# A change to a kernel

A Trainium2 kernel in raw Bass. Each change is traced through the code before it is run; then its result is given, and at the end why.

## The inputs

From the reference program:

~~~python
D_MODEL = 1024
BATCH = 1
SEQ = 256
DEPTH = 2
N_MIXERS = 2
N_A = (DEPTH + 1) // 2
N_B = DEPTH // 2
D_FF = 2816
LRU_WIDTH = D_MODEL
LRU_HEADS = 16
LRU_HEAD_DIM = LRU_WIDTH // LRU_HEADS
LRU_C = 8.0
CONV_WIDTH = 4
SG_WIDTH = D_MODEL
SG_HEADS = 8
SG_HEAD_DIM = SG_WIDTH // SG_HEADS
CHUNK = 128
NORM_EPS = 1e-6
N_META = 16
ATT_HEAD_DIM = 64
ATT_HEADS = D_MODEL // ATT_HEAD_DIM
ATT_KV_HEADS = ATT_HEADS // 8
ATT_WIDTH = ATT_HEADS * ATT_HEAD_DIM
ATT_KV_WIDTH = ATT_KV_HEADS * ATT_HEAD_DIM
WINDOW = 128
ATT_BLOCK = 128
ROT_DIM = ATT_HEAD_DIM // 4
ROPE_THETA = 500000.0
M_HEADS = 4
M_V_DIM = D_MODEL // M_HEADS
M_QK_DIM = M_V_DIM // 2
M_WIDTH = M_HEADS * M_V_DIM
M_QK_WIDTH = M_HEADS * M_QK_DIM
CHUNK_2 = 64
CONV_K = 4
MIX_WIDTH = ATT_WIDTH + M_WIDTH
SPLIT_SIZES = (ATT_WIDTH, ATT_KV_WIDTH, ATT_KV_WIDTH, ATT_WIDTH,
               M_QK_WIDTH, M_QK_WIDTH, M_WIDTH, M_HEADS, M_HEADS, M_WIDTH, M_WIDTH)
IN_WIDTH = sum(SPLIT_SIZES)
EPS = 1e-6
def setup_inputs(seed=0):
    out = dict(first_inputs(seed))
    for name, value in second_inputs(seed + 1).items():
        if name != "x":
            out[name + "_2"] = value
    return out
def setup_inputs(seed=0):
    import zlib
    import numpy as np
    out = dict(_drawn_inputs(seed))
    spreads = {}
    factors = {'rec_gate_a_b': 8.0,
     'rec_gate_x_b': 8.0,
     'sg_v_norm': 3.509,
     'norm_g_2': 8.0,
     'attn_q_norm_g_2': 8.0,
     'attn_k_norm_g_2': 8.0,
     'attn_sink_2': 8.0,
     'mlstm_conv_b_2': 46.096,
     'mlstm_b_i_2': 64.0,
     'mlstm_out_norm_g_2': 8.0}
    for name, (base, spread) in spreads.items():
        noise = np.random.default_rng([zlib.crc32(name.encode()), seed]).standard_normal(out[name].shape)
        drawn = base * np.exp(spread * noise) if base else spread * noise
        out[name] = __import__('jax').numpy.asarray(drawn.astype(out[name].dtype))
    for name, factor in factors.items():
        out[name] = (out[name] * factor).astype(out[name].dtype)
    return out
~~~

## The kernel

This version passes the check below. Parts that the changes do not touch are left out, as marked.

~~~python
import numpy as np
import concourse.bass as bass
from concourse import mybir
from contextlib import ExitStack
P = 128
D = 1024
NC8 = D // P
SEQ = 256
META = 16
L = META + SEQ
FF = 2816
NF = FF // P
DEPTH = 2
KU = 4
CU = 256
# ... lines 16 to 20 left out
ATT_H, DH, M_H, QK_D = 16, 64, 4, 128
ROT = 16
M_MIN = -41.0
WORK_SLOTS = 65
AW = 3 * P
# ... lines 26 to 31 stand in the diff
C_AQ, C_KV, C_AG, C_MQK, C_MV, C_MIF, C_MO, C_MG = 0, 1024, 1280, 2304, 3328, 4352, 4360, 5384
CONST_W = dict(ident=P, tri=P, amask=AW, tmask=L, mmask=P, rot=P, swap=P, head_mean=2, cos=L, sin=L, sel=(NC8 + 1) * P)
CONST_AT = {}
# ... lines 35 to 38 left out
CONST_ALL = _at
def constants():
    c = {n: np.zeros((P, w), np.float32) for n, w in CONST_W.items()}
    i = np.arange(P)
    c["ident"][i, i] = 1
    c["tri"][:] = i[:, None] <= i[None, :]
# ... lines 45 to 48 left out
    c["tmask"][:] = NEG * hidden(2 * P + i[:, None] % TAIL, np.arange(L)[None])
    c["mmask"][:] = BIG * (i[None] < i[:, None])
    half = ROT // 2
    for h0 in (0, DH):
# ... lines 53 to 55 left out
    c["swap"][i, (i + DH) % P] = 1
    c["head_mean"][i, i // DH] = 1.0 / DH
# ... lines 58 to 60 left out
    for h0 in (0, DH):
# ... lines 62 to 64 left out
    for k in range(NC8 + 1):
        for e in range(2):
            c["sel"][2 * k + e, k * P + e * DH:k * P + (e + 1) * DH] = 1
    return np.concatenate([c[n] for n in CONST_W], 1)
PAR = {}
for _t, _rows in enumerate([
# ... lines 71 to 138 left out
def build_stack(nc: bass.Bass, consts, x, ffn1_norm, ffn1_w_in, ffn1_w_out, mix_norm, ffn2_norm, ffn2_w_in, ffn2_w_out,
# ... lines 140 to 150 left out
    with ExitStack() as ctx:
        def sb(name, shape, dt=fp32):
            return ctx.enter_context(nc.sbuf_tensor(name, shape, dt))
        def sem(name):
            return ctx.enter_context(nc.semaphore(name))
# ... lines 156 to 164 left out
        con = sb("con", [P, CONST_ALL])
        ones = sb("ones", [P, P])
# ... lines 167 to 174 left out
        work = sb("work", [P, WORK_SLOTS * L])
        pre = sb("pre", [P, 2, L + 3])
        bank = [ctx.enter_context(nc.psum_tensor(f"bank{i}", [P, 512], fp32)) for i in range(8)]
        def cst(name, rows=P):
            return con[0:rows, CONST_AT[name]:CONST_AT[name] + CONST_W[name]]
        ident, tri = cst("ident"), cst("tri")
        def pcol(name, k, rows=P):
            t, r, _ = PAR[name]
            return par[0:rows, t, r + k:r + k + 1]
        at = [0]
        def region(slots, width=L):
            o = at[0]
            at[0] += slots * width
            assert at[0] <= WORK_SLOTS * L, at[0]
            return work[:, o:o + slots * width].rearrange("p (c n) -> p c n", n=width)
        ffn_t, ffn_s, ffn_r, ffn_h = (region(2, SEQ) for _ in range(4))
        mixer_at = at[0]
        rec_t, rec_s = (work[:, o * SEQ:(o + 4) * SEQ].rearrange("p (c n) -> p c n", n=SEQ) for o in (0, 4))
        rec_y, rec_x, rec_a, rec_g = (region(NC8, SEQ) for _ in range(4))
        rec_p = region(NC8, SEQ + 3)
        blocks_a, blocks_x = region(NC8, P), region(NC8, P)
        decay = region(12, NC8)
        ws_raw, ws_t, bs_all = region(NC8, P), region(NC8, P), region(NC8, P)
        at[0] = mixer_at
        sg_u, sg_v, sg_s = (region(NC8, SEQ) for _ in range(3))
        v_tok = region(2, D)
# ... lines 201 to 228 stand in the diff
        g_x2 = cos_g
        sinks = sb("sinks", [P, DEPTH * ATT_H])
        sink_tail = sb("sink_tail", [P, 2 * DEPTH])
# ... lines 232 to 234 left out
        xrow = work[:, 0:3 * D].rearrange("p (t n) -> p t n", n=D)
        orow = work[:, 0:2 * D].rearrange("p (t n) -> p t n", n=D)
        w_loaded = [sem(f"w_loaded{i}") for i in range(RING)]
        hi_made = sem("hi_made")
        lo_made = sem("lo_made")
        unit_done = sem("unit_done")
        first_done = sem("first_done")
        tile_read = sem("tile_read")
        act_hi = sem("act_hi")
# ... lines 244 to 249 stand in the diff
        par_t, par_ready, xt_done, xt_read = sem("par_t"), sem("par_ready"), sem("xt_done"), sem("xt_read")
        sq_done, last_sq, sum_done, rms_done = sem("sq_done"), sem("last_sq"), sem("sum_done"), sem("rms_done")
        pool_ch, dch, ach = sem("pool_ch"), sem("dch"), sem("ach")
        final_new, fin_sq, fin_sum = sem("final_new"), sem("fin_sq"), sem("fin_sum")
        decay_e, decay_v = sem("decay_e"), sem("decay_v")
        conv_new, gates_mm, gates_sig, gated_in, ax_new, a2_new, mult2, mult_new = (
            sem(n) for n in ("conv_new", "gates_mm", "gates_sig", "gated_in", "ax_new", "a2_new", "mult2", "mult_new"))
        rec_gelu, rec_bx, scanned = sem("rec_gelu"), sem("rec_bx"), sem("scanned")
        sg_gelu, sg_sqs, sg_sum, sg_rms = sem("sg_gelu"), sem("sg_sqs"), sem("sg_sum"), sem("sg_rms")
        ws_tr, ws_read, vt_tr, vt_read, sg_mm, sg_read = (
            sem(n) for n in ("ws_tr", "ws_read", "vt_tr", "vt_read", "sg_mm", "sg_read"))
        cos_ready, qsq_new, qc_new, turn_mm, q_ready = (
            sem(n) for n in ("cos_ready", "qsq_new", "qc_new", "turn_mm", "q_ready"))
        rs_new, rt_mm, rt_read, k_ready, tail_new = (
            sem(n) for n in ("rs_new", "rt_mm", "rt_read", "k_ready", "tail_new"))
        kx_mm, kx_read, k_swapped = sem("kx_mm"), sem("kx_read"), sem("k_swapped")
        s_mm, s_max, s_exp, s_rec, s_prob0, s_prob = (
            sem(n) for n in ("s_mm", "s_max", "s_exp", "s_rec", "s_prob0", "s_prob"))
        s_tr, s_pt, s_pv, s_out = sem("s_tr"), sem("s_pt"), sem("s_pv"), sem("s_out")
        g_nx, g_e, g_cm, g_exp = sem("g_nx"), sem("g_e"), sem("g_cm"), sem("g_exp")
        tap0, conv2_new, qk_tanh, qk_new, mt_tr, mt_read = (
            sem(n) for n in ("tap0", "conv2_new", "qk_tanh", "qk_new", "mt_tr", "mt_read"))
        m_bc, m_qk, m_arg_new, m_exp_new, m_pt_new = (
            sem(n) for n in ("m_bc", "m_qk", "m_arg_new", "m_exp_new", "m_pt_new"))
        m_num, m_sq, m_den, m_ms, ms_read = sem("m_num"), sem("m_sq"), sem("m_den"), sem("m_ms"), sem("ms_read")
        m_diag, m_bb, m_sb, m_hm = sem("m_diag"), sem("m_bb"), sem("m_sb"), sem("m_hm")
        gate_act, ot_tr, stored = sem("gate_act"), sem("ot_tr"), sem("stored")
        ot_read = [sem(f"ot_read{g}") for g in range(4)]
# ... lines 278 to 289 left out
        SG_LOADS = 16 * (3 + 16 * DEPTH + 3)
        @block.sync
        def _(sp):
# ... lines 293 to 301 stand in the diff
            srcs = {n: a.rearrange("l (c p) -> (l c) p", p=P) for n, a in rows.items()}
            srcs["final_norm"] = final_norm.rearrange("(c p) -> c p", p=P)
            srcs["rec_conv_w"] = rec_conv_w[0].rearrange("k (c p) -> (k c) p", p=P)
# ... lines 305 to 308 left out
            def parameters():
                for n, src in srcs.items():
                    t, r, k = PAR[n]
                    sp.dma_start(par_rows[r:r + k, t, :], src).then_inc(par_loaded, 16)
                for n, src in (("attn_q_norm_g_2", attn_q_norm_g_2), ("attn_k_norm_g_2", attn_k_norm_g_2)):
                    t, r, k = PAR[n]
                    for e in range(2):
                        sp.dma_start(par_rows[r:r + k, t, e * DH:(e + 1) * DH], src).then_inc(par_loaded, 16)
            def load(U, src, wait):
                n = UNITS[U][3]
                if wait is not None:
                    sp.wait_ge(lo_made, wait)
                sp.dma_start(raw[:, U % RING, 0:n, :], src).then_inc(w_loaded[U % RING], 16)
            small = [(ws_raw[:, :, :], sg_w_s[0].rearrange("h p q -> p h q")),
                     (bs_all[:, :, :], sg_b_s[0].rearrange("(o h) p -> o h p", o=1).broadcast_to((P, NC8, P))),
                     (sinks[:, :], attn_sink_2.rearrange("(o l) h -> o (l h)", o=1).broadcast_to((P, DEPTH * ATT_H)))]
            for g, src in enumerate((mlstm_b_i_2, mlstm_b_f_2)):
                small.append((gbias[:, g * DEPTH:(g + 1) * DEPTH], src.rearrange("l h -> h l")))
            for l in range(DEPTH):
                heads = attn_sink_2[l].rearrange("(g c e) -> g e c", g=2, e=2)
                for g in range(2):
                    for e in range(2):
                        src = heads[g, e].rearrange("(c o) -> c o", o=1).broadcast_to((4, TAIL))
                        dst = sink_tail[e * DH:(e + 1) * DH, 2 * l + g:2 * l + g + 1]
                        for c in range(4):
                            small.append((dst[c * TAIL:(c + 1) * TAIL, :], src[c:c + 1, :].rearrange("c t -> t c")))
            small.append((con[:, P:CONST_ALL], consts[:, P:CONST_ALL]))
            assert 16 * len(small) == SG_LOADS
            def straight(name, first=0):
                ub, pb, npairs = PHASES[name]
                for pr in range(pb + first, pb + npairs):
                    for U, _, n in PAIRS[pr]:
                        src, l, k0, n, c0 = UNITS[U]
                        a = dram[src][l]
                        if name == "out01":
                            for dst, s_ in small[2 * (U - ub):2 * (U - ub) + 2]:
                                sp.dma_start(dst, s_).then_inc(sg_loaded, 16)
                        if name.startswith("mif"):
                            sp.wait_ge(lo_made, U - RING + 1)
                            for g in range(2):
                                sp.dma_start(raw[:, U % RING, 0:n, 32 * g:32 * g + 4],
# ... lines 350 to 354 left out
            def gate_up(name):
                ub, pb, _ = PHASES[name]
                src, l, _, _, _ = UNITS[ub]
                cols = dram[src][l].rearrange("(s k p) (f j n) -> s f j p k n", k=KU, p=P, f=2, n=CU)
                first = 1 if ub == 0 else 0
                def turn(i):
                    for j in range(4):
                        U = ub + j
                        wait = U - RING + 1 + 4 * i
                        load(U, cols[j % 2, j // 2, i], None if isinstance(i, int) and wait <= 0 else wait)
# ... lines 365 to 370 left out
            sp.wait_ge(zero_set, 1)
# ... lines 372 to 389 left out
            for g, (c0, n, ts) in enumerate(OUT_GROUPS):
                sp.wait_ge(ot_read[g], 1)
                for t in ts:
                    cols = slice(c0 * P, (c0 + n) * P)
                    sp.dma_start(out[0, t * P:(t + 1) * P, cols], orow[:, t, cols]).then_inc(stored, 16)
            sp.wait_ge(stored, 16 * 6)
# ... lines 396 to 403 left out
        def _(pe):
            mm = nc.tensor.matmul
            def unit(U, k0, n, pair, npair_off, xs, N, first, last, ready, off, tiles=2, wide_x=False,
# ... lines 407 to 410 left out
                for m in range(tiles):
# ... lines 412 to 415 left out
                    for j in range(n):
# ... lines 417 to 424 left out
                        mm(acc, wh, xh, start=first and j == 0, stop=False)
                        mm(acc, wh, xl, start=False, stop=False)
                        i_ = mm(acc, wl, xh, start=False, stop=last and j == n - 1)
# ... lines 428 to 435 left out
            def pair(pr, xs, N, ready=None, after=None, tiles=2, wide_x=False, mid=None):
                us = units_of(pr)
                for j, (U, k0, n) in enumerate(us):
# ... lines 439 to 442 left out
            def norm_sum(n, T0):
                pe.wait_ge(sq_done, n + 1)
                mm(bank[4][:, T0:L], ones[:, :], sumsq[:, T0:L], start=True, stop=False)
                pe.wait_ge(last_sq, n + 1)
                mm(bank[4][:, T0:L], ones[:, :], rms[:, T0:L], start=False, stop=True).then_inc(sum_done, 1)
            def in_phase(name, n, ready):
# ... lines 449 to 454 left out
                with pe.Fori(1, FF // CU) as i:
                    off_half[0] = 4 * i
                    for p in range(2):
                        us = units_of(pb + p)
                        for j, (U, k0, nk) in enumerate(us):
                            unit(U, k0, nk, pb + p, 0, xs, SEQ, j == 0, j == 1, None, 4 * i)
            def out_phase(name, ready, N=SEQ, after=None):
                ub, pb, npairs = PHASES[name]
                for p in range(npairs):
                    pair(pb + p, ys, N, ready=ready if p == 0 else None)
# ... lines 465 to 479 stand in the diff
                pe.wait_ge(par_loaded, 16 * 17)
                pe.wait_ge(xt_read, NC8)
                for t in range(2):
                    rows = sum(k for (tt, _, k) in PAR.values() if tt == t)
                    i_ = nc.tensor.transpose(bank[5][:, t * P:t * P + rows], par_rows[0:rows, t, :], ident[0:rows, 0:rows])
# ... lines 485 to 487 left out
            def gate_products(p):
                for c in (2 * p, 2 * p + 1):
# ... lines 490 to 492 left out
                    mm(bank[4 + c % 4][:, 0:SEQ], blocks_a[:, c, :], rec_x[:, c, :], start=True, stop=True)
                    mm(bank[4 + c % 4][:, SEQ:2 * SEQ], blocks_x[:, c, :], rec_x[:, c, :], start=True,
# ... lines 495 to 512 left out
            for p in range(4):
                pair(pb + p, xs, SEQ, ready=SPLITS["x_sg_b"] if p == 0 else None,
                     after=(lambda j: norm_sum(4, META) if j == 1 else None) if p == 0 else None)
                if p == 0:
                    pe.wait_ge(sg_loaded, SG_LOADS)
                    for c in range(NC8):
                        i_ = nc.tensor.transpose(bank[5 + c // 4][:, (c % 4) * P:(c % 4 + 1) * P], ws_raw[:, c, :], ident)
# ... lines 520 to 524 left out
            for t in range(2):
                i_ = mm(bank[4][:, t:t + 1], sumsq[:, META + t * P:META + (t + 1) * P], ones[:, 0:1], start=True, stop=True)
            i_.then_inc(sg_sum, 1)
            pe.wait_ge(ws_read, 2)
            for g in range(4):
# ... lines 530 to 532 left out
                for c in range(c0, c0 + 4):
                    i_ = nc.tensor.transpose(bank[5 + g % 3][:, (c % 4) * P:(c % 4 + 1) * P],
                                             sg_v[:, c, t * P:(t + 1) * P], ident)
                i_.then_inc(vt_tr, 1)
            pair(pb + 1, xs, SEQ)
            for c in range(NC8):
# ... lines 539 to 542 left out
                for t in range(2):
                    i_ = mm(bank[4 + c % 4][:, t * P:(t + 1) * P], v_tok[:, t, c * P:(c + 1) * P], ws_t[:, c, :],
# ... lines 545 to 553 left out
            def rows_of(g, pb):
                c0, n, ts = OUT_GROUPS[g]
                pe.wait_ge(tile_read, 2 * pb + c0 + n)
                for i, t in enumerate(ts):
                    for c in range(n):
# ... lines 559 to 564 stand in the diff
                    n = 9 * l + c
                    if c == 0:
                        pe.wait_ge(rms_done, 8 + l)
                        if l:
                            pe.wait_ge(m_hm, M_H * l)
# ... lines 570 to 576 stand in the diff
                        pe.wait_ge(q_ready, n - 1)
                    mm(bank[5 + n % 2][:, 0:L], rot_g[:, 0 if c else 1, :], qs[:, n % 2, :], start=True,
                       stop=True).then_inc(turn_mm, 1)
                def rt(step):
# ... lines 581 to 590 stand in the diff
                    pe.wait_ge(rs_new, l + 1)
                    pe.wait_ge(q_ready, 9 * (l + 1))
                    for t, (a, b) in enumerate(LT):
                        i_ = tr(bank[5][0:NR, a:b], norms[0:b - a, 3, NR * t:NR * (t + 1)], ident[0:b - a, 0:b - a])
                    i_.then_inc(rt_mm, 1)
                def kx():
                    pe.wait_ge(k_ready, l + 1)
                    mm(bank[4][:, 0:L], cst("swap"), k_att, start=True, stop=True)
                    for t, (a, b) in enumerate(LT):
                        tr(bank[5][0:b - a, t * P:(t + 1) * P], v_att[:, a:b], ident)
                    pe.wait_ge(g_exp, l + 1)
                    for t, (a, b) in enumerate(LT):
                        for w, r in enumerate((3, 5)):
                            at = 3 * P + 8 * t + 4 * w
                            i_ = tr(bank[5][0:b - a, at:at + 4], g_row[0:4, r, a:b], ident[0:4, 0:4])
                    i_.then_inc(kx_mm, 1)
                def att(v):
                    if 2 <= v <= len(ITEMS) + 1:
# ... lines 609 to 614 left out
                        for j in range(3):
                            if j == 1:
                                pe.wait_ge(s_prob, n + 1)
                            if hd is None and j == 2:
                                i_ = tr(bank[5][0:TAIL, 2 * P:3 * P], p[:, 2 * P:2 * P + TAIL], ident)
                            else:
                                i_ = tr(bank[5][:, j * P:(j + 1) * P], p[:, j * P:(j + 1) * P], ident)
                        i_.then_inc(s_tr, 1)
                    if v < len(ITEMS):
                        g, hd = ITEMS[v]
                        n = I0 + v
# ... lines 626 to 666 stand in the diff
                    pe.wait_ge(tile_read, 2 * PHASES[f"mv{l}"][1] + c + 1)
                    if n:
                        pe.wait_ge(mt_read, n)
                    for t, (a, b) in enumerate(LT):
                        i_ = tr(bank[6][0:b - a, t * P:(t + 1) * P], mv[:, c, a:b], ident)
                    i_.then_inc(mt_tr, 1)
                def ml(hd, stage):
                    n = M_H * l + hd
                    if stage == 0:
                        if hd == 0:
                            pe.wait_ge(qk_new, NC8 * (l + 1))
                            pe.wait_ge(s_max, I0 + len(ITEMS))
# ... lines 679 to 688 stand in the diff
                        pe.wait_ge(m_pt_new, n + 1)
                        if hd == 0:
                            pe.wait_ge(mt_read, NC8 * (l + 1))
                            pe.wait_ge(s_out, 10 * (l + 1))
                        else:
                            pe.wait_ge(m_hm, n)
# ... lines 695 to 714 stand in the diff
                        pe.wait_ge(m_diag, n + 1)
# ... lines 716 to 722 stand in the diff
                u = [0]
                def visits(j):
                    if l == 0 and u[0] == 1:
                        pe.wait_ge(fin_sum, 1)
                        mm(bank[4][:, 0:L], ones[:, :], sumsq[:, 0:L], start=True, stop=True).then_inc(sum_done, 1)
# ... lines 728 to 756 left out
        def _(act):
            activation = nc.scalar.activation
            chain = [0]
            def split_w(U, off=0):
# ... lines 761 to 766 left out
                nc.scalar.copy(w_hi[:, s, 0:n, :], raw[:, s, 0:n, :]).then_inc(hi_made, 1)
            def split_x(dst, k, N, src, scale=None):
                if scale is None:
                    i_ = nc.scalar.copy(xview(dst, k, N), src)
# ... lines 771 to 784 left out
            def gate_turn(pb, ub, i, first=None):
# ... lines 786 to 795 left out
                for m in range(2):
# ... lines 797 to 802 left out
                    nc.scalar.copy(dst, ffn_h[:, m, :]).then_inc(act_hi, 1)
# ... lines 804 to 824 left out
            for c in range(NC8):
                act.wait_ge(xt_read, c + 1)
# ... lines 827 to 929 left out
            for l in range(DEPTH):
                I0 = len(ITEMS) * l
                T0 = META if l == DEPTH - 1 else 0
                def turn(c):
                    n = 9 * l + c
                    src = k_att if c == 0 else q[:, c - 1, :]
# ... lines 936 to 940 left out
                    activation(qsq[:, n % 2, :], src, ACT.Square).then_inc(qsq_new, 1)
                def rt():
                    act.wait_ge(rt_mm, 2 * l + 1)
# ... lines 944 to 950 stand in the diff
                        n = I0 + v - 2
                        act.wait_ge(s_tr, n + 1)
                        if v >= 4:
                            act.wait_ge(s_pv, n - 1)
                        dst = pt[:, v % 2, :]
                        if hd is None:
                            nc.scalar.copy(dst[:, 0:2 * P], bank[5][:, 0:2 * P])
                            i_ = nc.scalar.copy(dst[0:TAIL, 2 * P:AW], bank[5][0:TAIL, 2 * P:AW])
                        else:
                            i_ = nc.scalar.copy(dst, bank[5][:, 0:AW])
                        i_.then_inc(s_pt, 1)
                    if v < len(ITEMS):
# ... lines 963 to 968 left out
                        s, pr = score[:, i, :], prob[:, i, :]
# ... lines 970 to 972 left out
                        rq = [norms[:, 3, NR * t + 2 + hd:NR * t + 3 + hd] for t in range(2)] if hd is not None else None
# ... lines 974 to 980 left out
                def silu(c):
# ... lines 982 to 984 left out
                    activation(gate_t[:, c % 2, :], qk[:, c, :], ACT.Tanh, scale=0.5).then_inc(qk_tanh, 1)
                def mvt_chunk(c):
                    act.wait_ge(mt_tr, NC8 * l + c + 1)
                    nc.scalar.copy(mvt[:, 0:2, c * P:(c + 1) * P], bank[6][:, 0:2 * P].rearrange("p (t n) -> p t n", n=P))
                    nc.scalar.copy(mvt[0:TAIL, 2, c * P:(c + 1) * P], bank[6][0:TAIL, 2 * P:3 * P]).then_inc(mt_read, 1)
                def ml(hd, stage):
                    n = M_H * l + hd
                    if stage == 0:
# ... lines 993 to 995 left out
                        def e(t, x0, x1, src):
                            a, b = LT[t]
                            return activation(m_arg[0:b - a, MOFF[t] + x0 - a:MOFF[t] + x1 - a], src, ACT.Exp, scale=-1.0,
# ... lines 999 to 1010 left out
                    if stage == 3:
# ... lines 1012 to 1014 left out
                        nc.scalar.copy(s_b, bank[5][:, 0:L]).then_inc(m_sb, 1)
# ... lines 1016 to 1029 left out
                for ph in STREAM:
                    pb = PHASES[f"{ph}{l}"][1]
                    for p in range(PHASES[f"{ph}{l}"][2]):
                        for j, (U, _, _) in enumerate(units_of(pb + p)):
# ... lines 1034 to 1043 left out
                            if j == 1:
                                T = 2 * (pb + p)
                                if ph == "mif":
                                    act.wait_ge(g_nx, l + 1)
                                    activation(g_row[0:4, 2, :], g_row[0:4, 1, :], ACT.Exp).then_inc(g_e, 1)
                                if ph == "mqk" and p == 0:
                                    act.wait_ge(g_cm, l + 1)
                                    activation(g_row[0:4, 5, :], g_row[0:4, 5, :], ACT.Exp, scale=-1.0).then_inc(g_exp, 1)
# ... lines 1052 to 1075 left out
            for g in range(2):
                act.wait_ge(ot_tr, g + 1)
                nc.scalar.copy(orow[:, g, 0:4 * P], bank[4 + g][:, :]).then_inc(ot_read[g], 1)
        @block.gpsimd
        def _(pool):
# ... lines 1081 to 1084 left out
            def link(i_):
                chain[0] += 1
                i_.then_inc(pool_ch, 1)
                pool.wait_ge(pool_ch, chain[0])
# ... lines 1089 to 1112 left out
            squares(lambda c: h[:, c, META:L], lambda c: pool.wait_ge(xt_read, c + 1), META, sq_done)
# ... lines 1114 to 1136 left out
            h_squares(5, "sg_out", META)
            pool.wait_ge(tile_read, 2 * PHASES["in12"][1])
            nc.gpsimd.memset(norms[:, :, :], 1.0)
# ... lines 1140 to 1145 stand in the diff
            gate_scale(3)
            h_squares(6, "out12", META)
            pool.wait_ge(fin_sq, 2)
# ... lines 1149 to 1156 left out
            for l in range(DEPTH):
# ... lines 1158 to 1170 left out
                def turn(c):
                    n = 9 * l + c
                    src = k_att if c == 0 else q[:, c - 1, :]
# ... lines 1174 to 1176 left out
                        if l:
                            pool.wait_ge(m_hm, M_H * l)
                    if n >= 2:
# ... lines 1180 to 1185 stand in the diff
                    TT(qk[:, c, :], qk[:, c, :], gate_t[:, c % 2, :], ADD).then_inc(qk_new, 1)
                for u in range(STREAM_UNITS):
                    for kind, n in VISITS[u]:
# ... lines 1189 to 1193 left out
        def _(dve):
            V = nc.vector
            TT, TS, STT = V.tensor_tensor, V.tensor_scalar, V.scalar_tensor_tensor
            chain = [0]
            def link(i_):
                chain[0] += 1
                i_.then_inc(dch, 1)
                dve.wait_ge(dch, chain[0])
# ... lines 1202 to 1218 left out
            def inverse(n, T0):
                dve.wait_ge(rms_done, n + 1)
                link(V.reciprocal(rstd[:, T0:L], rms[:, T0:L]))
# ... lines 1222 to 1279 left out
                            op1=ADD).then_inc(tile_read, 1)
                        if g is not None:
                            split_x(x_lo, x_hi, c, N, h[:, c, T0:L], count + c, g(c))
# ... lines 1283 to 1292 stand in the diff
                if c == 3:
                    split_w(0)
            split_w(1)
            split_w(2)
            def parameters():
                rows1 = sum(k for (t, _, k) in PAR.values() if t == 1)
                dve.wait_ge(par_t, 2)
                V.tensor_copy(par[:, 0, 16:P], bank[5][:, 16:P])
                V.tensor_copy(par[:, 1, 0:rows1], bank[5][:, P:P + rows1]).then_inc(par_ready, 1)
# ... lines 1302 to 1304 left out
            def log1p(dst, e, t0, t1, t2, part=None):
                if part in (None, 0):
                    link(TS(t0, e, 2.0, None, ADD))
                    link(V.reciprocal(t1, t0))
# ... lines 1309 to 1318 left out
            V.tensor_copy(decay[:, 11, :], decay[:, 0, :]).then_inc(decay_v, 1)
# ... lines 1320 to 1345 left out
            def scans(cs):
# ... lines 1347 to 1350 left out
                for c in cs:
                    dve.wait_ge(rec_bx, c + 1)
                    V.tensor_tensor_scan(rec_g[:, c, :], rec_a[:, c, :], rec_x[:, c, :], 0.0, MUL, ADD).then_inc(scanned, 1)
# ... lines 1354 to 1465 left out
            for l in range(DEPTH):
# ... lines 1467 to 1469 left out
                def tables():
# ... lines 1471 to 1476 left out
                    TS(rot_g[:, 0, :], cst("rot"), gq, sc, MUL, MUL)
                    TS(rot_g[:, 1, :], cst("rot"), gk, None, MUL).then_inc(cos_ready, 1)
                def gates_in(pr):
# ... lines 1480 to 1483 left out
                    TT(g_row[0:4, 3, :], b0[0:4, 0:L], rstd[0:4, :], MUL)
                    link(TT(g_row[0:4, 0, :], b0[32:36, 0:L], rstd[32:36, :], MUL))
                    TS(g_row[0:4, 3, :], g_row[0:4, 3, :], gbias[:, l:l + 1], None, ADD)
                    link(TS(g_row[0:4, 0, :], g_row[0:4, 0, :], gbias[:, DEPTH + l:DEPTH + l + 1], None, ADD))
                    V.tensor_copy(g_row[0:1, 4, 0:1], g_row[0:1, 0, 0:1]).then_inc(tile_read, 2)
                    STT(out=g_row[0:4, 1, :], in0=g_row[0:4, 0, :], scalar=-1.0, in1=g_row[0:4, 0, :], op0=MUL,
                        op1=MIN).then_inc(g_nx, 1)
                def forget_rows(part):
                    if part < 3:
                        if part == 0:
                            dve.wait_ge(g_e, l + 1)
                        log1p(g_row[0:4, 5, :], g_row[0:4, 2, :], g_row[0:4, 1, :], exp_b[0:4, :], m_b[0:4, :], part)
                        return
                    link(STT(out=g_row[0:4, 1, :], in0=g_row[0:4, 0, :], scalar=0.0, in1=g_row[0:4, 5, :], op0=MIN, op1=SUB))
                    link(V.memset(g_row[0:4, 0, :], 1.0))
                    link(V.tensor_tensor_scan(g_row[0:4, 2, :], g_row[0:4, 0, :], g_row[0:4, 1, :], 0.0, MUL, ADD))
                    link(TT(g_row[0:4, 3, :], g_row[0:4, 3, :], g_row[0:4, 2, :], SUB))
                    link(V.tensor_tensor_scan(g_row[0:4, 4, :], g_row[0:4, 3, :], g_row[0:4, 3, :], 0.0, MAX, MAX))
                    link(TT(g_row[0:4, 5, :], g_row[0:4, 2, :], g_row[0:4, 4, :], ADD))
                    TS(g_row[0:4, 5, :], g_row[0:4, 5, :], M_MIN, None, MAX).then_inc(g_cm, 1)
                def rs():
                    dve.wait_ge(turn_mm, 9 * (l + 1))
                    W = 2 * NR
                    TS(norms[:, 0, 0:W], bank[4][:, 0:W], EPS, None, ADD)
                    link(TS(norms[0:TAIL, 0, W:W + NR], bank[4][0:TAIL, W:W + NR], EPS, None, ADD))
                    rsqrt(norms[:, 3, :], norms[:, 0, :], norms[:, 1, :])
                    TS(norms[:, 2, :], norms[:, 3, :], -1.0, None, MUL).then_inc(rs_new, 1)
                def turn(c):
                    n = 9 * l + c
                    dst = k_att if c == 0 else q[:, c - 1, :]
                    dve.wait_ge(turn_mm, n + 1)
                    TT(dst, bank[5 + n % 2][:, 0:L], qc[:, n % 2, :], ADD).then_inc(q_ready, 1)
                def rt():
                    dve.wait_ge(rt_mm, 2 * l + 2)
                    TT(k_att, k_att, bank[6][:, 0:L], MUL).then_inc(k_ready, 1)
                    for g in range(2):
                        for e in range(2):
                            i_ = TT(q_tail[g * DH:(g + 1) * DH, g, e * DH:(e + 1) * DH].rearrange("p (c t) -> p c t", t=TAIL),
                                    q[e * DH:(e + 1) * DH, 4 * g:4 * g + 4, 2 * P:L],
                                    bank[7][e * DH:(e + 1) * DH, 4 * g * TAIL:4 * (g + 1) * TAIL].rearrange(
                                        "p (c t) -> p c t", t=TAIL), MUL)
# ... lines 1525 to 1532 stand in the diff
                    if v < len(ITEMS):
                        g, hd = ITEMS[v]
                        n = I0 + v
                        i = v % 2
                        s, mx, nm = score[:, i, :], att_s[:, 3 * i, :], att_s[:, 3 * i + 1, :]
# ... lines 1538 to 1540 left out
                        if hd is None:
                            link(V.tensor_tensor_reduce(s[:, 0:L], bank[4][:, 0:L], cst("tmask"), 1.0, NEG, ADD, MAX, mx[:, 0:1]))
                            TS(nm[:, 0:1], mx[:, 0:1], -1.0, neg_tail[:, 2 * l + g:2 * l + g + 1], MUL, MIN).then_inc(s_max, 1)
                        else:
                            am = cst("amask")
                            V.tensor_tensor_reduce(s[:, 0:P], bank[4][:, 0:P], am[:, 0:P], 1.0, NEG, ADD, MAX, mx[:, 0:1])
                            link(V.tensor_tensor_reduce(s[:, P:AW], bank[4][:, P:AW], am[:, P:AW], 1.0, NEG, ADD, MAX,
                                                        mx[:, 1:2]))
                            for t in range(2):
                                at = NR * t + 2 + hd
                                i_ = TS(nm[:, t:t + 1], mx[:, t:t + 1], norms[:, 2, at:at + 1],
                                        neg_sinks[:, l * ATT_H + hd:l * ATT_H + hd + 1], MUL, MIN)
                            i_.then_inc(s_max, 1)
                    if v >= 3:
                        g, hd = ITEMS[v - 3]
                        n = I0 + v - 3
                        if hd is None:
                            dve.wait_ge(s_pv, n + 1)
                            V.tensor_copy(q[:, 4 * g:4 * g + 4, 2 * P:L],
                                          bank[7][:, 0:DH].rearrange("p (c t) -> p c t", t=TAIL)).then_inc(s_out, 1)
                        elif hd % 2:
                            dve.wait_ge(s_pv, n + 1)
                            V.tensor_copy(q[:, hd // 2, 0:2 * P], bank[7][:, 0:2 * P]).then_inc(s_out, 1)
                def att_later(v):
                    if v < len(ITEMS):
# ... lines 1566 to 1568 left out
                        V.reciprocal(att_s[:, 8 + i, 0:2], att_s[:, 10 + i, 0:2]).then_inc(s_rec, 1)
# ... lines 1570 to 1572 left out
                def conv(p):
                    for k in range(1, 4):
                        for m in range(2):
# ... lines 1576 to 1579 left out
                            i_ = STT(out=qk[:, c, :], in0=pre[:, m, k:k + L], scalar=w, in1=qk[:, c, :], op0=MUL, op1=ADD)
# ... lines 1581 to 1594 left out
                def ml_later(hd, stage):
                    n = M_H * l + hd
                    small = ((slice(0, P), slice(0, 2)), (slice(0, TAIL), slice(2, 3)))
                    if stage == 0:
# ... lines 1599 to 1605 left out
                        STT(out=m_pt[0:TAIL, W01:MW], in0=bank[5][0:TAIL, W01:MW], scalar=0.25 * QK_D ** -0.5,
                            in1=m_arg[0:TAIL, W01:MW], op0=MUL, op1=MUL).then_inc(m_pt_new, 1)
# ... lines 1608 to 1666 left out
                def gated_lo(ph, p):
                    for m in range(2):
# ... lines 1669 to 1671 left out
                        cols = slice(k * L + T0, (k + 1) * L)
                        src = q if ph == "ag" else mv
                        TT(y_lo[:, cols], src[:, c, T0:L], y_hi[:, cols].bitcast(fp32), SUB).then_inc(act_ready, 1)
# ... lines 1675 to 1792 left out
~~~

## The check

Each version is built for the chip and then run in the instruction-level simulator with its race detector on. The run must end, and the outputs must be finite and agree with the reference within bounds. A version can fail by a data race, a semaphore race, a deadlock, NaN or inf, wrong values, a read of memory that it has not written, or a refusal by the build. The simulator fills memory that was never written with NaN and refuses most reads of bytes that still belong to an earlier tile.

## Change 1, to the kernel above

~~~diff
--- before.py
+++ after.py
@@ -26,6 +26,8 @@
 LT = [(0, 128), (128, 256), (256, 272)]
 NT = len(LT)
 TAIL = 16
+FULL = 80
+VZ = 5 * DH
 NR = 2 * (NC8 + 1)
 MOFF = [0, L, L + (L - 128)]
 MW = MOFF[2] + 16
@@ -201,28 +203,37 @@
         sg_r = region(8, 2)
         at[0] = 0
         q = region(NC8)
+        qk_at = at[0]
+        qk = region(NC8)
         k_att, k_swap, v_att = region(1)[:, 0], region(1)[:, 0], region(1)[:, 0]
-        qk = region(NC8)
         mv = region(NC8)
         mvt = region(3, D)
         prob = region(2, AW)
         score = region(2, MW)
+        norm_at = at[0]
+        norms = region(4, NT * NR)
         pt = region(2, AW)
-        va_t = region(3, P)
+        own_at = at[0]
+        va_z = region(3, VZ)
         q_tail = region(2, P)
         cos_g = region(2)
         rot_g = region(2, P)
         qsq = score[:, :, 0:L]
         qc, qs = pt[:, :, 0:L], prob[:, :, 0:L]
-        norms = region(4, NT * NR)
         r_t = region(1)[:, 0]
         att_s = region(12, 4)
         g_row = region(6)
         g_tok = region(3, 8)
         den_s = region(8, 4)
-        s_b = region(1)[:, 0]
-        diag = region(3, P)
+        s_b = work[:, own_at:own_at + L]
+        diag = work[:, own_at + L:own_at + L + 3 * P].rearrange("p (c n) -> p c n", n=P)
+        k_up = cos_g
         m_arg, m_pt = score[:, 0, :], score[:, 1, :]
+        pt_at = norm_at - MW
+        def wide_qk(c, a):
+            return work[:, qk_at + c * L + a:qk_at + c * L + a + FULL]
+        def wide_pt(at_):
+            return work[:, pt_at + at_:pt_at + at_ + FULL]
         n_sq = pt[:, :, 0:L]
         gate_x, gate_t = prob[:, :, 0:L], region(2)
         exp_b, m_b = gate_t[:, 0, :], gate_t[:, 1, :]
@@ -244,6 +255,7 @@
         act_ready = sem("act_ready")
         act_new = sem("act_new")
         silu_done, gate_scaled = sem("silu_done"), sem("gate_scaled")
+        meta_loaded, meta_t, meta_read, padded = (sem(n) for n in ("meta_loaded", "meta_t", "meta_read", "padded"))
         par_loaded, con_loaded, x_loaded, blk_loaded, sg_loaded, first_par = (
             sem(n) for n in ("par_loaded", "con_loaded", "x_loaded", "blk_loaded", "sg_loaded", "first_par"))
         ones_set, zero_set, cleared = sem("ones_set"), sem("zero_set"), sem("cleared")
@@ -293,9 +305,9 @@
             sp.dma_start(con[:, 0:P], consts[:, 0:P]).then_inc(con_loaded, 16)
             t, r, k = PAR["ffn1_norm"]
             sp.dma_start(par_rows[r:r + k, t, :], ffn1_norm.rearrange("l (c p) -> (l c) p", p=P)).then_inc(first_par, 16)
+            sp.dma_start(xrow[0:META, 2, :], meta_2).then_inc(meta_loaded, 16)
             for t in range(2):
                 sp.dma_start(xrow[:, t, :], x[0, t * P:(t + 1) * P, :]).then_inc(x_loaded, 16)
-            sp.dma_start(xrow[0:META, 2, :], meta_2).then_inc(x_loaded, 16)
             rows = dict(ffn1_norm=ffn1_norm, ffn2_norm=ffn2_norm, mix_norm=mix_norm,
                         rec_conv_b=rec_conv_b, rec_lambda=rec_lambda, sg_v_norm=sg_v_norm, norm_g_2=norm_g_2,
                         mlstm_conv_b_2=mlstm_conv_b_2, mlstm_out_norm_g_2=mlstm_out_norm_g_2)
@@ -465,15 +477,20 @@
             pe.wait_ge(con_loaded, 16)
             pe.wait_ge(first_par, 16)
             nc.tensor.transpose(bank[0][:, 0:16], par_rows[0:16, 0, :], ident[0:16, 0:16]).then_inc(par_t, 1)
-            pe.wait_ge(x_loaded, 48)
+            pe.wait_ge(meta_loaded, 16)
+            for c in range(NC8):
+                i_ = nc.tensor.transpose(bank[1][:, c * META:(c + 1) * META], xrow[0:META, 2, c * P:(c + 1) * P],
+                                         ident[0:META, 0:META])
+            i_.then_inc(meta_t, 1)
+            pe.wait_ge(x_loaded, 32)
             for c in range(NC8):
                 b = bank[4 + c % 4]
                 if c >= 4:
                     pe.wait_ge(xt_read, c - 3)
-                nc.tensor.transpose(b[:, 0:META], xrow[0:META, 2, c * P:(c + 1) * P], ident[0:META, 0:META])
                 for t in range(2):
-                    i_ = nc.tensor.transpose(b[:, META + t * P:META + (t + 1) * P], xrow[:, t, c * P:(c + 1) * P], ident)
+                    i_ = nc.tensor.transpose(b[:, t * P:(t + 1) * P], xrow[:, t, c * P:(c + 1) * P], ident)
                 i_.then_inc(xt_done, 1)
+            pe.wait_ge(meta_read, 1)
             pe.wait_ge(ones_set, 1)
             pe.wait_ge(par_ready, 1)
             def parameters():
@@ -559,6 +576,10 @@
                         i_ = tr(bank[4 + g][:, (i * n + c) * P:(i * n + c + 1) * P],
                                 h[:, c0 + c, META + t * P:META + (t + 1) * P], ident)
                 i_.then_inc(ot_tr, 1)
+            k_pad = ((k_up[:, 0, :], k_swap), (k_up[:, 1, :], k_att))
+            def v_pad(g, e, t):
+                at_ = DH + 2 * DH * g - DH * e
+                return va_z[:, t, at_:at_ + P]
             for l in range(DEPTH):
                 I0 = len(ITEMS) * l
                 def turn(c):
@@ -570,7 +591,8 @@
                     pe.wait_ge(qsq_new, n + 1)
                     for t, (a, b) in enumerate(LT):
                         at = NR * t + 2 * c
-                        mm(bank[4][0:b - a, at:at + 2], qsq[:, n % 2, a:b], cst("head_mean"), start=True, stop=True)
+                        w = max(b - a, FULL)
+                        mm(bank[4][0:w, at:at + 2], score[:, n % 2, a:a + w], cst("head_mean"), start=True, stop=True)
                     pe.wait_ge(qc_new, n + 1)
                     pe.wait_ge(cos_ready, l + 1)
                     if c >= 2:
@@ -581,10 +603,10 @@
                     if step:
                         pe.wait_ge(rt_read, l + 1)
                         at = CONST_AT["sel"]
-                        mm(bank[6][:, 0:L], con[0:NR, at:at + P], r_t[0:NR, :], start=True, stop=True)
+                        mm(bank[6][:, 0:L], con[:, at:at + P], r_t, start=True, stop=True)
                         for c in range(NC8):
                             at = CONST_AT["sel"] + (c + 1) * P
-                            i_ = mm(bank[7][:, c * TAIL:(c + 1) * TAIL], con[0:NR, at:at + P], r_t[0:NR, 2 * P:L],
+                            i_ = mm(bank[7][:, c * TAIL:(c + 1) * TAIL], con[:, at:at + P], r_t[:, 2 * P:L],
                                     start=True, stop=True)
                         i_.then_inc(rt_mm, 1)
                         return
@@ -626,41 +648,35 @@
                         if v == 0:
                             pe.wait_ge(k_swapped, l + 1)
                             pe.wait_ge(kx_read, l + 1)
+                            pe.wait_ge(padded, l + 2)
                         else:
                             pe.wait_ge(s_max, n)
                         if hd is None:
                             pe.wait_ge(tail_new, 2 * l + g + 1)
-                            rows = slice(g * DH, (g + 1) * DH)
-                            i_ = mm(bank[4][:, 0:L], q_tail[rows, g, :], k_att[rows, :], start=True, stop=True)
+                            i_ = mm(bank[4][:, 0:L], q_tail[:, g, :], k_pad[g][g], start=True, stop=True)
                         else:
-                            e = hd % 2
-                            rows = slice(e * DH, (e + 1) * DH)
-                            kk = k_att if g == e else k_swap
-                            qh = q[rows, hd // 2, :]
-                            mm(bank[4][:, 0:P], qh[:, 0:P], kk[rows, 0:P], start=True, stop=True)
-                            i_ = mm(bank[4][:, P:3 * P], qh[:, P:2 * P], kk[rows, 0:2 * P], start=True, stop=True)
+                            kk, qh = k_pad[g][hd % 2], q[:, hd // 2, :]
+                            mm(bank[4][:, 0:P], qh[:, 0:P], kk[:, 0:P], start=True, stop=True)
+                            i_ = mm(bank[4][:, P:3 * P], qh[:, P:2 * P], kk[:, 0:2 * P], start=True, stop=True)
                         i_.then_inc(s_mm, 1)
                     if v >= 3:
                         g, hd = ITEMS[v - 3]
                         n = I0 + v - 3
-                        vc = slice(g * DH, (g + 1) * DH)
                         p = pt[:, (v - 3) % 2, :]
                         pe.wait_ge(s_pt, n + 1)
                         if hd is None:
                             if n > 0:
                                 pe.wait_ge(s_out, (n // 9) * 5)
                             for e in range(2):
-                                o, cols = bank[7][e * DH:(e + 1) * DH, 0:DH], slice(e * DH, (e + 1) * DH)
-                                mm(o, va_t[:, 0, vc], p[:, 0:P][:, cols], start=True, stop=False)
-                                mm(o, va_t[:, 1, vc], p[:, P:2 * P][:, cols], start=False, stop=False)
-                                i_ = mm(o, va_t[0:TAIL, 2, vc], p[0:TAIL, 2 * P:3 * P][:, cols], start=False, stop=True)
+                                for t in range(NT):
+                                    i_ = mm(bank[7][:, 0:DH], v_pad(g, e, t), p[:, t * P + e * DH:t * P + (e + 1) * DH],
+                                            start=e + t == 0, stop=e + t == NT)
                         else:
                             e = hd % 2
                             if e == 0:
                                 pe.wait_ge(s_out, (n // 9) * 5 + 1 + (n % 9 - 1) // 2)
-                            o = bank[7][e * DH:(e + 1) * DH, :]
-                            mm(o[:, 0:2 * P], va_t[:, 0, vc], p[:, 0:2 * P], start=True, stop=False)
-                            i_ = mm(o[:, P:2 * P], va_t[:, 1, vc], p[:, 2 * P:3 * P], start=False, stop=True)
+                            mm(bank[7][:, 0:2 * P], v_pad(g, e, 0), p[:, 0:2 * P], start=e == 0, stop=False)
+                            i_ = mm(bank[7][:, P:2 * P], v_pad(g, e, 1), p[:, 2 * P:3 * P], start=False, stop=e == 1)
                         i_.then_inc(s_pv, 1)
                 def mvt_chunk(c):
                     n = NC8 * l + c
@@ -679,10 +695,11 @@
                             pe.wait_ge(s_pt, I0 + len(ITEMS))
                         else:
                             pe.wait_ge(ms_read, n)
-                        mm(bank[4][:, 0:L], ident[0:4, hd:hd + 1].broadcast_to((4, P)), g_row[0:4, 4, :], start=True,
+                        mm(bank[4][:, 0:L], ident[:, hd:hd + 1].broadcast_to((P, P)), g_row[:, 4, :], start=True,
                            stop=True).then_inc(m_bc, 1)
                         for t, (a, b) in enumerate(LT):
-                            i_ = mm(bank[5][0:b - a, MOFF[t]:MOFF[t] + L - a], qk[:, 4 + hd, a:b], qk[:, hd, a:L],
+                            kt = qk[:, 4 + hd, a:b] if t < 2 else wide_qk(4 + hd, a)
+                            i_ = mm(bank[5][0:max(b - a, FULL), MOFF[t]:MOFF[t] + L - a], kt, qk[:, hd, a:L],
                                     start=True, stop=True)
                         i_.then_inc(m_qk, 1)
                     if stage == 1:
@@ -695,20 +712,22 @@
                         for w in range(2):
                             for t, (a, b) in enumerate(LT):
                                 at = (2 * hd + w) * P
-                                mm(bank[6 + w][:, a:L], mvt[0:b - a, t, at:at + P], m_pt[0:b - a, MOFF[t]:MOFF[t] + L - a],
+                                mm(bank[6 + w][:, a:L], mvt[:, t, at:at + P], m_pt[:, MOFF[t]:MOFF[t] + L - a],
                                    start=t == 0, stop=t == 2)
                         for j, (ja, jb) in enumerate(LT):
                             for t, (a, b) in enumerate(LT[:j + 1]):
                                 at = MOFF[t] + ja - a
-                                i_ = mm(bank[4][0:jb - ja, 400 + j:401 + j], m_pt[0:b - a, at:at + jb - ja],
-                                        ones[0:b - a, 0:1], start=t == 0, stop=t == j)
+                                pj = m_pt[:, at:at + jb - ja] if j < 2 else wide_pt(at)
+                                i_ = mm(bank[4][0:max(jb - ja, FULL), 400 + j:401 + j], pj, ones[:, 0:1], start=t == 0,
+                                        stop=t == j)
                         i_.then_inc(m_num, 1)
                     if stage == 2:
                         pe.wait_ge(m_sq, n + 1)
                         pe.wait_ge(m_den, n + 1)
                         for j, (a, b) in enumerate(LT):
                             for w in range(2):
-                                i_ = mm(bank[4][0:b - a, 408 + j:409 + j], n_sq[:, w, a:b], ones[:, 0:1], start=w == 0,
+                                o = max(b - a, FULL)
+                                i_ = mm(bank[4][0:o, 408 + j:409 + j], pt[:, w, a:a + o], ones[:, 0:1], start=w == 0,
                                         stop=w == 1)
                         i_.then_inc(m_ms, 1)
                     if stage == 3:
@@ -716,7 +735,8 @@
                         if hd < M_H - 1:
                             pe.wait_ge(m_pt_new, n + 2)
                         for j, (a, b) in enumerate(LT):
-                            i_ = mm(bank[5][:, a:b], ones[0:b - a, :], diag[0:b - a, j, 0:b - a], start=True, stop=True)
+                            sum_of = ones[:, :] if j < 2 else tri[:, TAIL - 1:TAIL].broadcast_to((P, P))
+                            i_ = mm(bank[5][:, a:b], sum_of, diag[:, j, 0:b - a], start=True, stop=True)
                         i_.then_inc(m_bb, 1)
                 do = dict(turn=turn, rs=lambda n: None, rt=rt, kx=lambda n: kx(), att=att,
                           silu=lambda n: None, mvt=mvt_chunk, ml=lambda hs: ml(*hs))
@@ -944,7 +964,9 @@
                     nc.scalar.copy(r_t[0:NR, :], bank[5][0:NR, 0:L]).then_inc(rt_read, 1)
                 def kx():
                     act.wait_ge(kx_mm, l + 1)
-                    nc.scalar.copy(k_swap, bank[4][:, 0:L]).then_inc(k_swapped, 1)
+                    act.wait_ge(padded, l + 2)
+                    nc.scalar.copy(k_swap[DH:P, :], bank[4][DH:P, 0:L])
+                    nc.scalar.copy(k_up[0:DH, 1, :], bank[4][0:DH, 0:L]).then_inc(k_swapped, 1)
                 def att(v):
                     if 2 <= v <= len(ITEMS) + 1:
                         g, hd = ITEMS[v - 2]
@@ -1140,6 +1162,13 @@
             nc.gpsimd.memset(den_s[:, :, :], 1.0)
             nc.gpsimd.memset(g_tok[:, :, :], 0.0)
             nc.gpsimd.memset(att_s[:, :, :], 0.0)
+            nc.gpsimd.memset(q_tail[:, :, :], 0.0)
+            nc.gpsimd.memset(k_swap, 0.0)
+            nc.gpsimd.memset(r_t, 0.0)
+            nc.gpsimd.memset(g_row[:, 4, :], 0.0)
+            nc.gpsimd.memset(pt[:, :, :], 0.0)
+            nc.gpsimd.memset(m_pt[:, MOFF[2]:MW], 0.0)
+            nc.gpsimd.memset(mvt[:, 2, :], 0.0).then_inc(padded, 1)
             pool.wait_ge(sg_loaded, SG_LOADS)
             nc.gpsimd.tensor_scalar(neg_sinks[:, :], sinks[:, :], -1.0, None, MUL)
             nc.gpsimd.tensor_scalar(neg_tail[:, :], sink_tail[:, :], -1.0, None, MUL).then_inc(cleared, 1)
@@ -1180,6 +1209,10 @@
                         pool.wait_ge(q_ready, n - 1)
                     TT(qs[:, n % 2, :], src, cst("sin"), MUL)
                     TT(qc[:, n % 2, :], src, cos_g[:, 0 if c else 1, :], MUL).then_inc(qc_new, 1)
+                    if c == NC8:
+                        nc.gpsimd.memset(va_z[:, :, :], 0.0)
+                        pool.wait_ge(qc_new, n + 1)
+                        nc.gpsimd.memset(k_up[:, :, :], 0.0).then_inc(padded, 1)
                 def silu(c):
                     pool.wait_ge(qk_tanh, NC8 * l + c + 1)
                     link(TT(gate_t[:, c % 2, :], gate_t[:, c % 2, :], qk[:, c, :], MUL))
@@ -1283,10 +1316,12 @@
             dve.wait_ge(par_t, 1)
             V.tensor_copy(par[:, 0, 0:16], bank[0][:, 0:16]).then_inc(par_ready, 1)
             dve.wait_ge(par_ready, 1)
+            dve.wait_ge(meta_t, 1)
+            V.tensor_copy(h[:, :, 0:META], bank[1][:, 0:NC8 * META].rearrange("p (c n) -> p c n", n=META)).then_inc(meta_read, 1)
             for c in range(NC8 + 1):
                 if c < NC8:
                     dve.wait_ge(xt_done, c + 1)
-                    V.tensor_copy(h[:, c, :], bank[4 + c % 4][:, 0:L]).then_inc(xt_read, 1)
+                    V.tensor_copy(h[:, c, META:L], bank[4 + c % 4][:, 0:SEQ]).then_inc(xt_read, 1)
                 if c:
                     dve.wait_ge(xt_read, c)
                     split_x(x_lo, x_hi, c - 1, SEQ, h[:, c - 1, META:L], c - 1, pcol("ffn1_norm", c - 1))
@@ -1525,8 +1560,12 @@
                         i_.then_inc(tail_new, 1)
                 def kx():
                     dve.wait_ge(kx_mm, l + 1)
-                    V.tensor_copy(va_t[:, 0:2, :], bank[5][:, 0:2 * P].rearrange("p (t n) -> p t n", n=P))
-                    V.tensor_copy(va_t[0:TAIL, 2, :], bank[5][0:TAIL, 2 * P:3 * P])
+                    dve.wait_ge(padded, l + 2)
+                    V.tensor_copy(k_up[0:DH, 0, :], k_att[0:DH, :])
+                    V.memset(k_att[0:DH, :], 0.0)
+                    for t, (a, b) in enumerate(LT):
+                        V.tensor_copy(va_z[0:b - a, t, DH:VZ].rearrange("p (g n) -> p g n", n=P)[:, :, 0:DH],
+                                      bank[5][0:b - a, t * P:(t + 1) * P].rearrange("p (g n) -> p g n", n=DH))
                     V.tensor_copy(g_tok[:, 0:2, :], bank[5][:, 3 * P:3 * P + 16].rearrange("p (t n) -> p t n", n=8))
                     V.tensor_copy(g_tok[0:TAIL, 2, :], bank[5][0:TAIL, 3 * P + 16:3 * P + 24]).then_inc(kx_read, 1)
                 def att(v):
~~~

### Trace

1. The hunks in order.
   - Constants FULL=80 and VZ=320.
   - Layout of `work`: qk, norms and va_z move. s_b and diag now lie in va_z's bytes, k_up aliases cos_g, and the wide_qk and wide_pt views are new.
   - Semaphores meta_loaded, meta_t, meta_read and padded. The meta DMA moves to its own semaphore.
   - PE start: meta transposes go into bank 1, and x_loaded drops to 32.
   - k_pad and v_pad; head_mean with width 80; rt with K=128; attention scores and PV with K=128; mLSTM matmuls with K=128 or M=80.
   - ACT kx, Pool memsets with padded, the DVE start, DVE kx.

2. Space, in fp32 columns. q ends at 2176, qk 4352, k_att/k_swap/v_att 5168, mv 7344, mvt 10416, prob 11184, score (2 × MW, MW=432) 12048, norms (4 × 54) 12264, pt 13032, va_z 13992, q_tail 14248, cos_g 14792, rot_g 15048, r_t 15320, att_s 15368, g_row 17000, g_tok 17024, den_s 17056, gate_t 17600. The limit is 65 × 272 = 17680, so it fits. s_b plus diag need 272 + 384 = 656 columns, and va_z has 960.

3. Start. meta_loaded reaches 16 from one DMA. Eight transposes of 16 columns fill bank 1 columns 0..127. The DVE waits `meta_t, 1` and copies 8 × 16 into h. PE waits `meta_read, 1` after the chunk loop and before the products. x_loaded has two DMAs, and `pe.wait_ge(x_loaded, 32)` asks for both. The chunk copy reads bank columns 0:SEQ, which the two transposes write.

4. Are the new wide reads of written bytes?
   - Turn reads score[:, n%2, 256:336]; columns 272..335 are not qsq. Score occupies 11184..12047. rec_p occupied 10240..12311 on all partitions during the recurrent stage, in chunks of SEQ+3. Its writes are left out, but a padded convolution input has to be filled whole.
   - The extra products land in rows 16..79 of bank 4, and `rs` reads only 0:TAIL there.
   - wide_qk with c=7 ends 64 columns inside k_att, which is written. With c=4..6 it enters the next qk chunk, complete by `qk_new, NC8*(l+1)`.
   - wide_pt with at=416 ends 64 columns into norms, memset to 1.0 over all rows. With at=400 it takes 48 columns of norms.
   - n_sq reads pt up to column 336 of 384, and pt was memset.

   The junk rows stay in rows 16..79.

5. Does K=128 add junk to a sum?
   - rt: rows from NR of `sel` are zero by construction, and r_t is memset.
   - m_bc: ident is zero outside row hd; g_row row 4 is memset, and only rows 0:4 are written later.
   - mvt[:, 2] and m_pt[:, 416:432] are zero below row 16. Attention writes score columns 0:384 and qsq 0:272, so the m_pt tail survives to layer 1.
   - diag j=2: the stationary is tri column 15, which is 1 for rows 0..15 and 0 after. diag[:, 2, 0:16] is own_at+528..543, which is va_z t=1 offset 208..223. That is v data of the second head, written in all 128 rows, so the product is zero times finite.
   - Tail PV: va_z[:, 2] is zero below row 16, and pt there holds zeros, qc or older probabilities, all finite.

6. Which key block does each k_pad hold? [0][0]=k_up0 has head 0 in rows 0:64. [0][1]=k_swap has head 0 in rows 64:128, its lower half zeroed once. [1][0]=k_up1 has the swapped head 1 in rows 0:64. [1][1]=k_att has head 1 in rows 64:128 after the memset. q_tail is zero in the half not written. All four agree with the old row slices.

7. v_pad: at_ = 64 + 128g − 64e. g=0,e=0 gives 64..191 (v, zero); g=0,e=1 gives 0..127 (zero, v); g=1,e=0 gives 192..319, ending at VZ; g=1,e=1 gives 128..255. The copies land at 64..127 and 192..255.

8. PV accumulation in bank 7. The even head starts on 0:2P and the odd head adds with start=False, its bits already set over all columns. Only the odd head triggers the DVE copy. The next even head waits s_out. Tail: start at e+t=0 and stop at e+t=3, so one group of six matmuls. The Trainium skill's `first_mm` rule is respected: no second start falls inside an open group.

9. padded: one initial increment, then one per layer at c == NC8. Waits of l+2 ask for 2, then 3. Pool's turn does not depend on kx, so no cycle appears. In layer 0 a consumer at 2 also sees the initial memsets.

10. Reused bytes between layers. va_z is cleared after Pool waited `m_hm, M_H*l`, hence after layer 0's diag and s_b readers. Within a layer, PE's stage 1 waits `s_out, 10*(l+1)`, so va_z's readers are done before diag or s_b is written. cos_g is cleared only after `pool.wait_ge(qc_new, n + 1)`. The later users of g_x2 = cos_g, and `tables`, are left out. The DVE has passed every s_mm of a layer before the next layer's tables; g_x2's moment cannot be formed from the printed lines.

11. DVE kx: `V.tensor_copy(k_up[0:DH, 0, :], k_att[0:DH, :])`, then `V.memset(k_att[0:DH, :], 0.0)` with no link. Is it a race? It is a write after a read on one engine. PE's swap product on k_att is behind kx_mm. The Trainium skill warns that a DVE read of freshly written bytes needs a semaphore, but does not measure the opposite direction; the assumption here is in-order streaming: an instruction behind another enters the pipe after it, and both walk the same partitions in the same direction. The memset therefore writes behind the copy's reads. The kernel links a similar pair in forget_rows (STT, then memset of g_row 0), and Pool waits in step 10, so some doubt remains about the detector.

12. Early Pool memsets come after `tile_read, 2 * PHASES["in12"][1]`. ws_raw, ws_t, bs_all, v_tok and the rec buffers were consumed before in12's tiles, so their bytes are free. The DVE's first g_row write follows rms_done, which goes back through Pool's later squares.

13. Legality. M=80 and K=128 are within the array, outputs stay in one bank, partition starts are 0 or 64, and Pool touches only SBUF.

14. Weighing. No certain fault was met. Ranked risks: the unlinked write after read on k_att (step 11), then g_x2 against k_up (step 10). The riskiest new access otherwise is the tail read of pt rows below 16, closed by the memset of va_z before padded. The forecast is a pass, with a race as the main alternative.

Verdict before the run: it passes the check (chance of passing: 64 in 100).

### Result

The version failed with a data race.

~~~text
RaceCondition: Single-core race (core 0)
WRITE(work) without proper synchronization with prior op READ(work) which is DVE instruction #1000, but this WRITE is only synchronized with DVE instructions through #997.
Prior Instruction I-14512 : DVE TensorCopy wait:S[padded]>=2 out=[dt.float32@work_set+14248:[[17680, 64], [1, 272]]] in=[dt.float32@work_set+4352:[[17680, 64], [1, 272]]] 
Current Instruction I-14513 : DVE Memset out=[dt.float32@work_set+4352:[[17680, 64], [1, 272]]] mode=Const constant=0 
~~~

## Trying a fix

Step 11 of the trace found this pair. I-14512 is the TensorCopy that reads `k_att[0:DH, :]` at offset 4352, DVE instruction #1000. I-14513 is the Memset of those bytes, ordered only through #997. A completion wait must separate them, and `link` supplies it.

~~~diff
--- before.py
+++ after.py
@@ -1562,5 +1562,5 @@
                     dve.wait_ge(kx_mm, l + 1)
                     dve.wait_ge(padded, l + 2)
-                    V.tensor_copy(k_up[0:DH, 0, :], k_att[0:DH, :])
+                    link(V.tensor_copy(k_up[0:DH, 0, :], k_att[0:DH, :]))
                     V.memset(k_att[0:DH, :], 0.0)
                     for t, (a, b) in enumerate(LT):
~~~

The linked copy raises `dch`, and the DVE waits for that count before it issues the memset, so the write follows the finished read. The chain count advances with each call in both layers, and no byte or other semaphore changes. The remaining copies in `kx` write disjoint bytes from bank 5. The main risk is a second fault hidden behind this one, such as a left-out use of `g_x2` against `k_up`, or unwritten bytes in a wide read. Chance of passing: 77 in 100.

The patched version passed the check.

The run confirms that one completion wait between the copy and the memset of `k_att[0:DH, :]` satisfies the race detector, and that no hidden fault fails this check; it was not run on a chip. The patch cures the fault. The whole change is kept, and the printed lines show no other place to mend.

## Why change 1 failed

The deciding rule comes from the message: a DVE write over bytes that an earlier DVE instruction reads needs a wait or an explicit drain between them. The code agrees in `forget_rows`. Before the change `kx` had no write to `k_att`, and its copies only read bank 5, so no such pair existed there.

Harm on a chip is not settled. The Trainium skill's DVE page measures same-engine stale reads, not a write behind a read. It says consecutive DVE ops can start early when not held. By its model the memset is not held here: both outputs start in quadrant 0 of SBUF.

The trace in hindsight. Step 11 asked the right question and closed it wrongly. It assumed that "The memset therefore writes behind the copy's reads" because both instructions "walk the same partitions in the same direction". The same DVE page says an fp32 SBUF-to-SBUF copy can run in 2×_2P, where port 1 reads the second half at the same time as port 0 reads the first, so one shared ascending walk was not established.

The step named the evidence itself: `forget_rows` has `link(STT(... in0=g_row[0:4, 0, :] ...))` before `link(V.memset(g_row[0:4, 0, :], 1.0))`. The later scan needs the STT result as well, but the memset's own `link` would cover that, since it follows the STT. The first `link` is there for the write over a read. `kx` had no such `link`, which was visible before the run.

Step 10's doubt about `g_x2` and `k_up` applies unchanged to the patched version, which passed. The other recounted numbers stand: 17600 of 17680 columns, and `k_att` at 4352 and `cos_g` at 14248.

To carry over. When a change adds a DVE instruction that overwrites bytes a preceding DVE instruction reads, look for a completion wait between the two, such as this kernel's `link`. Queue order on the DVE alone does not satisfy this race detector.
